# A change to a kernel

A Trainium2 kernel in raw Bass. Each change is traced through the code before it is run; then its result is given, and at the end why.

## The inputs

From the reference program:

~~~python
D_MODEL = 1024
BATCH = 1
SEQ = 512
DEPTH = 2
GRID_W = 64
CTX_LEN = 256
HEAD_DIM = 64
N_HEADS = D_MODEL // HEAD_DIM
A_HEADS = 3 * N_HEADS // 8
A_KV = 2
B_HEADS = N_HEADS // 4
C_HEADS = N_HEADS - A_HEADS - B_HEADS
C_KV = 2
MIX_WIDTH = N_HEADS * HEAD_DIM
WINDOW = 128
A_BLOCK = 128
NA_KH = 8
NA_KW = 16
NA_QCOLS = 16
NA_SLAB = NA_QCOLS + NA_KW
C_BLOCK = 128
FFN_HIDDEN = ((8 * D_MODEL + 3 * 256 - 1) // (3 * 256)) * 256
ROPE_THETA = 10000.0
EPS = 1e-6
NEG_INF = -1e30
_IN_WIDTHS = (A_HEADS * HEAD_DIM, A_KV * HEAD_DIM, A_KV * HEAD_DIM,
              B_HEADS * HEAD_DIM, B_HEADS * HEAD_DIM, B_HEADS * HEAD_DIM,
              C_HEADS * HEAD_DIM, C_KV * HEAD_DIM, C_KV * HEAD_DIM)
IN_WIDTH = sum(_IN_WIDTHS)
IN_SPLIT_POINTS = tuple(int(v) for v in np.cumsum(_IN_WIDTHS)[:-1])
kernel_name = 'hymba_style_diffusion_hybrid_block'
_drawn_inputs = setup_inputs
def setup_inputs(seed: int = 0) -> dict:
    key = jax.random.key(seed)
    ks = jax.random.split(key, 17)
    f32 = jnp.float32
    def nrm(k, shape, s):
        return jax.random.normal(k, shape, f32) * s
    return {
        'x': nrm(ks[0], (BATCH, SEQ, D_MODEL), 1.0),
        'c': nrm(ks[1], (BATCH, D_MODEL), 1.0),
        'ctx': nrm(ks[2], (BATCH, CTX_LEN, D_MODEL), 1.0),
        'c_ctx': nrm(ks[3], (D_MODEL,), 1.0),
        'w_mod': nrm(ks[4], (DEPTH, D_MODEL, 6 * D_MODEL), 0.5 * D_MODEL ** -0.5),
        'b_mod': nrm(ks[5], (DEPTH, 6 * D_MODEL), 0.01),
        'norm_attn': 1.0 + nrm(ks[6], (DEPTH, D_MODEL), 0.01),
        'norm_ffn': 1.0 + nrm(ks[7], (DEPTH, D_MODEL), 0.01),
        'w_in': nrm(ks[8], (DEPTH, D_MODEL, IN_WIDTH), D_MODEL ** -0.5),
        'qk_norm': 1.0 + nrm(ks[9], (DEPTH, 6, HEAD_DIM), 0.01),
        'sink': nrm(ks[10], (DEPTH, A_HEADS), 0.5),
        'rpb': nrm(ks[11], (DEPTH, B_HEADS, 2 * NA_KH - 1, 2 * NA_KW - 1), 0.1),
        'w_out': nrm(ks[12], (DEPTH, MIX_WIDTH, D_MODEL), MIX_WIDTH ** -0.5),
        'w_gate': nrm(ks[13], (DEPTH, D_MODEL, FFN_HIDDEN), D_MODEL ** -0.5),
        'w_up': nrm(ks[14], (DEPTH, D_MODEL, FFN_HIDDEN), D_MODEL ** -0.5),
        'w_down': nrm(ks[15], (DEPTH, FFN_HIDDEN, D_MODEL), FFN_HIDDEN ** -0.5),
    }
def setup_inputs(seed=0):
    import zlib
    import numpy as np
    out = dict(_drawn_inputs(seed))
    spreads = {}
    factors = {'b_mod': 4.519, 'norm_attn': 8.0, 'norm_ffn': 8.0, 'qk_norm': 8.0, 'sink': 8.0, 'rpb': 8.0}
    for name, (base, spread) in spreads.items():
        noise = np.random.default_rng([zlib.crc32(name.encode()), seed]).standard_normal(out[name].shape)
        drawn = base * np.exp(spread * noise) if base else spread * noise
        out[name] = __import__('jax').numpy.asarray(drawn.astype(out[name].dtype))
    for name, factor in factors.items():
        out[name] = (out[name] * factor).astype(out[name].dtype)
    return out
~~~

## The kernel

This version passes the check below. Parts that the changes do not touch are left out, as marked.

~~~python
from contextlib import ExitStack
import numpy as np
import concourse.bass as bass
from concourse import mybir
F32 = mybir.dt.float32
I32 = mybir.dt.int32
F32R = mybir.dt.float32r
F16 = mybir.dt.float16
BF16 = mybir.dt.bfloat16
ALU = mybir.AluOpType
ACT = mybir.ActivationFunctionType
AX_X = mybir.AxisListType.X
P = 128
D = 1024
KT = D // P
LAT, CTX = 512, 256
TOK = LAT + CTX
DEPTH = 2
GRID_W, ROWS = 64, 8
# ... lines 20 to 27 left out
SINK_COL = 127
# ... lines 29 to 43 left out
QKV = (
# ... lines 45 to 52 left out
N_QK = sum(w[0] != "v" for w, *_ in QKV)
O_V = [0, 0, 0, 2, 3, 1, 1, 1]
N_ROPE = sum(w in "qk" for w, *_ in QKV)
QK_UNITS = [j for j, (w, *_) in enumerate(QKV) if w[0] != "v"]
N_LOCAL = sum(w in ("kb", "qb") for w, *_ in QKV)
# ... lines 58 to 63 left out
def attention_steps(layer):
# ... lines 65 to 74 left out
    def context(o):
        for t in range(2):
            for half in range(2):
# ... lines 78 to 83 left out
                out.append(dict(group=g, q=Q_HEAD[q][half], k=K_HEAD[k][half], q0=LAT + 128 * t, k0=0, local=0,
# ... lines 85 to 117 left out
    before = [p for p in STEPS[:g] if p["layer"] == s["layer"]][-2:]
# ... lines 119 to 138 left out
    return len(s["chunks"])
def bank_order():
    out = []
    for l in range(DEPTH):
        for i in range(len(LAYER_STEPS[l]) + 4):
            if 2 <= i < len(LAYER_STEPS[l]) + 2:
                g = LAYER_STEPS[l][i - 2]
                out += [("p", upto(g, n_chunks) + c) for c in range(len(STEPS[g]["chunks"]))]
            if l == 0 and i in MOD_STEP:
                out.append(("m", MOD_STEP[i]))
    return out
# ... lines 150 to 156 stand in the diff
        at = [(nc.sbuf_base + 63) // 64 * 64]
        def place(name, shape, dt, where=None):
            size = (2 if dt in (F16, BF16) else 4) * int(np.prod(shape[1:]))
            addr = at[0] if where is None else where
            if where is None:
                at[0] += (size + 63) // 64 * 64
            return nc.alloc_sbuf_tensor_at(name, shape, dt, offset=addr)
        def sem(name):
            return stack.enter_context(nc.semaphore(name))
        x_t = place("x_t", [P, KT, TOK], F32)
        raw_w = [place(f"raw_w{i}", [P, 8, P], F32) for i in range(2)]
        split_w = [place(f"split_w{i}", [P, 2, 8, P], F32R) for i in range(2)]
# ... lines 169 to 175 stand in the diff
        window = place("window", [P, 2, P], BF16)
        columns = place("columns", [P, 3, 32], F32)
        eps = place("eps", [P, 1], F32)
        root_first = place("root_first", [P, 1], F32)
        norm_root = place("norm_root", [P, TOK // P], F32)
        norm_inv = place("norm_inv", [P, TOK // P], F32)
        q_scale = place("q_scale", [P, N_ROWS], F32)
        row_max = place("row_max", [P, 3], F32)
        score_scale = place("score_scale", [P, 3, DEPTH * 3], F32)
        v_max = place("v_max", [P, DEPTH * 4, 2], F32)
# ... lines 186 to 228 left out
        q_n = [place(f"q_n{i}", [P, LAT], F32, c0 + 6144 + i * 2048) for i in range(2)]
        q_raw = [place(f"q_raw{i}", [P, TOK], F32, c0 + 10240 + i * 3072) for i in range(2)]
        q_sin = place("q_sin", [P, LAT], F32, c0 + 16384)
# ... lines 232 to 249 left out
        acc = [stack.enter_context(nc.psum_tensor(f"acc{i}", [P, 1024], F32)) for i in range(2)]
        side = stack.enter_context(nc.psum_tensor("side", [P, 1024], F32))
        small = stack.enter_context(nc.psum_tensor("small", [P, 512], F32))
# ... lines 253 to 278 left out
        bound_step, bound_ps, act_scaled = sem("bound_step"), sem("bound_ps"), sem("act_scaled")
        hi_w, split_ready, unit_done = sem("hi_w"), sem("split_ready"), sem("unit_done")
        vec_ps, vec_ready, silu_c_ready = sem("vec_ps"), sem("vec_ready"), sem("silu_c_ready")
        masks_ready, sinks_ready = sem("masks_ready"), sem("sinks_ready")
        scale_step, rows_ready, scale_ps, scale_ready = sem("scale_step"), sem("rows_ready"), sem("scale_ps"), sem("scale_ready")
        t_ready, t_hi, t_lo = sem("t_ready"), sem("t_hi"), sem("t_lo")
        stack_in = [sem(f"stack_in{i}") for i in range(2)]
        v_step, v_scaled = sem("v_step"), sem("v_scaled")
        mod_ready, gain_ready = sem("mod_ready"), sem("gain_ready")
        xt_ps, xt_act, xt_dve = sem("xt_ps"), sem("xt_act"), sem("xt_dve")
        sq_ready, ssq_part, root_ready, inv_ready = sem("sq_ready"), sem("ssq_part"), sem("root_ready"), sem("inv_ready")
# ... lines 290 to 297 stand in the diff
        r_denom, prob_ps, prob_hi, prob_lo, o_ps, o_ready = (
            sem("r_denom"), sem("prob_ps"), sem("prob_hi"), sem("prob_lo"), sem("o_ps"), sem("o_ready"))
        o_summed = sem("o_summed")
        bias_x8, bias_ready = sem("bias_x8"), sem("bias_ready")
        ot_ps, ot_hi, ot_lo = sem("ot_ps"), sem("ot_hi"), sem("ot_lo")
        resid = sem("resid")
        silu_done, prod_done, hid_hi, hid_lo = sem("silu_done"), sem("prod_done"), sem("hid_hi"), sem("hid_lo")
        y_ps, y_act, y_dve = sem("y_ps"), sem("y_act"), sem("y_dve")
        block = stack.enter_context(nc.Block())
        def u_in(l):
            return l * (UNITS_PER_LAYER + len(ATTN_MOD))
# ... lines 309 to 332 left out
        def width(l):
            return TOK if l < DEPTH - 1 else LAT
        def parts(w):
            return [(0, 0, LAT), (1, LAT, TOK)][:1 if w == LAT else 2]
        def qk_before(j):
            return sum(w[0] != "v" for w, *_ in QKV[:j])
        def rope_before(j):
            return sum(w in "qk" for w, *_ in QKV[:j])
        def v_before(j):
            return sum(w[0] == "v" for w, *_ in QKV[:j])
        def stack_count(i):
            return sum(8 if QKV[QK_UNITS[n % N_QK]][0][0] == "k" else 4 for n in range(i % 2, i, 2))
# ... lines 345 to 347 left out
        def _(sp):
# ... lines 349 to 354 left out
                                 w_mod[0, :, D * s + n * i:D * s + n * i + n].rearrange("(k p) n -> p k n", p=P)
                                 ).then_inc(mod_start_in[i], 16)
            def load_in(l, j):
                u = u_in(l) + j
                for half in range(2):
                    c_ = QKV[j][3][half]
                    sp.dma_start(raw_w[u % 2][:, :, 64 * half:64 * half + 64],
                                 w_in[l, :, c_:c_ + 64].rearrange("(k p) n -> p k n", p=P)
                                 ).then_inc(raw_in[u % 2], 16)
            load_start(0)
            load_start(1)
# ... lines 366 to 372 stand in the diff
            sp.dma_start(sinks[:, :], bass.AP(sink.tensor, 0, [[0, P], [1, DEPTH * 6]])).then_inc(consts_in, 16)
            sp.wait_ge(xt_ps, KT)
            load_start(N_START - 1)
            n_rows = DEPTH * 4 * 15
            sp.wait_ge(zeros_set, 1)
            sp.dma_start(bias_dram.rearrange("a (b c) -> a b c", c=64), zeros[0:n_rows, :, :].broadcast_to((n_rows, 12, 64))).then_inc(zero_in, 16)
            def load_mod(n):
                ll, m = ATTN_MOD[n]
                u = u_mod(n)
                sp.wait_ge(split_ready, u - 1)
                sp.dma_start(raw_w[u % 2][:, :, :], w_mod[ll, :, P * m:P * m + P].rearrange("(k p) n -> p k n", p=P)
                             ).then_inc(raw_in[u % 2], 16)
            def inv_to_dram(l, j):
                if j not in QK_UNITS:
                    return
                i = l * N_QK + qk_before(j)
                w = TOK if QKV[j][0][0] == "k" else width(l)
# ... lines 390 to 394 left out
            def inv_from_dram(l, j):
                if j not in QK_UNITS:
                    return
                i = l * N_QK + qk_before(j)
                w = TOK if QKV[j][0][0] == "k" else width(l)
                sp.wait_ge(inv_out[i % 2], 16 * (i // 2 + 1))
                if i % N_QK < 2:
                    sp.wait_ge(scaled_ready, (2 * l + 1) * KT)
                else:
                    sp.wait_ge(q_normed, i - 1)
                for half in range(2):
                    src = bass.AP(inv_dram.tensor, (i % 2) * 2 * TOK + half * w, [[0, 64], [1, w]])
                    sp.dma_start(inv_b[i % 2][64 * half:64 * half + 64, 0:w], src).then_inc(inv_in[i % 2], 16)
            def stack_up(l, j):
                if j not in QK_UNITS:
                    return
                kind, t, _, _ = QKV[j]
                i = l * N_QK + qk_before(j)
# ... lines 413 to 424 left out
            for l in range(DEPTH):
                def load_out(j):
                    u = u_out(l) + j
                    sp.wait_ge(split_ready, ring_of[u] - 1)
                    for half in range(2):
                        rows = raw_w[u % 2][64 * half:64 * half + 64]
                        for k0, n, r0, step in ((0, 3, 192 * half, 64), (3, 2, 384 + 64 * half, 128), (5, 3, 640 + 192 * half, 64)):
                            src = bass.AP(w_out.tensor, (l * D + r0) * D + P * j, [[D, 64], [step * D, n], [1, P]])
                            sp.dma_start(rows[:, k0:k0 + n, :], src).then_inc(raw_in[u % 2], 16)
# ... lines 434 to 469 left out
                def load_bias(h, r):
                    src = bass.AP(bias_dram.tensor, ((l * 4 + h) * 15 + 7 - r) * 768, [[48, 16], [768, ROWS], [1, 48]])
                    sp.dma_start(wide[r::ROWS, h, :, :], src).then_inc(wide_in, 16)
# ... lines 473 to 484 left out
                def load_pair(f):
# ... lines 486 to 491 left out
                    for s, w in enumerate((w_gate, w_up)):
                        sp.dma_start(pair_raw[home(f)][:, s, :, :],
                                     w[l, :, f * P:f * P + P].rearrange("(k p) n -> p k n", p=P)).then_inc(pair_in[home(f)], 16)
                def load_down(ch, j):
                    u, n, f0 = u_down(l, ch) + j, CHUNKS[ch], sum(CHUNKS[:ch])
                    sp.wait_ge(split_ready, ring_of[u] - 1)
                    sp.dma_start(raw_w[u % 2][:, 0:n, :],
                                 w_down[l, f0 * P:(f0 + n) * P, P * j:P * j + P].rearrange("(k p) n -> p k n", p=P)
# ... lines 500 to 517 left out
        def _(pool):
# ... lines 519 to 521 left out
            def split(u, n):
# ... lines 523 to 526 left out
                pool.tensor_scalar(split_w[slot][:, 0, 0:n, :], raw_w[slot][:, 0:n, :], 1.0, 0.0,
                                   ALU.mult, ALU.add).then_inc(hi_w, 1)
# ... lines 529 to 531 left out
            for l in range(DEPTH):
                def rope_cos(j):
                    if not 0 <= j < 16 or QKV[j][0] not in "qk":
                        return
                    i = l * N_ROPE + rope_before(j)
                    pool.wait_ge(q_normed, l * N_QK + qk_before(j) + 1)
                    if l == 0 and i == 0:
                        pool.wait_ge(consts_in, N_CONST * 16)
                    qi = l * N_QK + qk_before(j)
                    pool.tensor_tensor(q_raw[qi % 2][:, 0:LAT], q_n[i % 2][:, :], cos[:, :], ALU.mult).then_inc(q_cos_ready, 1)
# ... lines 542 to 551 left out
                def bias_tables(h, i):
                    if h == 0 and i == 0:
                        if l == 0:
                            pool.wait_ge(consts_in, N_CONST * 16)
                        pool.wait_ge(wide_in, 16 * 4 * ROWS * (l + 1))
                        pool.wait_ge(unit_done, u_in(l) + 16)
                    if i == 0:
                        pool.tensor_scalar(wide[:, h, :, :], wide[:, h, :, :], score_scale[:, 1, 3 * l + 1:3 * l + 2], 0.0,
                                           ALU.mult, ALU.add).then_inc(bias_x8, 1)
# ... lines 561 to 566 left out
                def minus_top(g):
# ... lines 568 to 570 left out
                    pool.tensor_scalar(stat[:, 1, i:i + 1], stat[:, 0, i:i + 1], score_scale[:, 2, gi:gi + 1], SHIFT, ALU.mult,
                                       ALU.add).then_inc(neg_top, 1)
                def take_output(k):
# ... lines 574 to 578 left out
                    if k == 0:
                        pool.wait_ge(t_lo, N_QK * (l + 1))
                    r = stat[:, 3, i:i + 4].rearrange("p (s a) -> p s a", a=1).broadcast_to((P, 4, HD))
                    if k == 6 and not s["local"]:
                        for p in range(2):
                            pool.wait_ge(stack_in[p], 16 * stack_count(N_QK * (l + 1) + p))
                    if s["local"]:
                        pool.tensor_tensor(o[:, 0:4, s["o"]:s["o"] + HD], o_sum[gk % 2][:, :, :], r, ALU.mult).then_inc(o_ready, 1)
                    else:
                        pool.tensor_tensor(o[:, 4:6, s["o"]:s["o"] + 2 * HD].rearrange("p t (h d) -> p t h d", h=2),
                                           o_sum[gk % 2][:, :, :].rearrange("p (t h) d -> p t h d", h=2),
                                           r.rearrange("p (t h) d -> p t h d", h=2), ALU.mult).then_inc(o_ready, 1)
# ... lines 591 to 607 left out
                def split_pair(f, s):
# ... lines 609 to 611 left out
                    pool.tensor_scalar(raw, raw, weight_scale[:, 1, 2 * f + s:2 * f + s + 1], 0.0, ALU.mult, ALU.add
# ... lines 613 to 636 left out
        def _(pe):
            pe.wait_ge(vecs_in, N_VECS * 16)
            pe.wait_ge(ident_in, 16)
            pe.transpose(small[:, 0:P], rows_v[:, :], ident[:, :])
            pe.transpose(small[:, P:P + N_ROWS], rows_c[:, :], ident[0:N_ROWS, 0:N_ROWS]).then_inc(vec_ps, 1)
            pe.wait_ge(x_in, 16)
            pe.wait_ge(ctx_in, 16)
            for k in range(KT):
                if k >= 2:
                    pe.wait_ge(xt_act if k % 2 == 0 else xt_dve, k // 2)
                for t in range(6):
                    mm = pe.transpose(acc[k % 2][:, P * t:P * t + P], tokens[:, t, P * k:P * k + P], ident[:, :])
                mm.then_inc(xt_ps, 1)
            pe.wait_ge(rows_ready, 1)
            pe.transpose(side[:, 0:N_ROWS], rows_s[:, :], ident[0:N_ROWS, 0:N_ROWS]).then_inc(scale_ps, 1)
# ... lines 652 to 679 left out
            def first_modulations(i):
# ... lines 681 to 685 left out
                ps = acc[1][0:2, 512:1024] if i == 1 else small[0:2, :]
# ... lines 687 to 690 left out
            def turn_first_modulations(i):
# ... lines 692 to 694 left out
                for a in range(2 * START_TILES):
                    mm = pe.transpose(mod_ps[:, 2 * a:2 * a + 2], mod_rows[:, 512 * i + P * a:512 * i + P * a + P], ident[0:2, 0:2])
# ... lines 697 to 709 left out
            def spread_inverse(nu, w):
                pe.wait_ge(inv_ready, nu + 1)
                for t in range(w // P):
                    mm = pe.matmul(side[:, P * t:P * t + P], norm_inv[:, t:t + 1].broadcast_to((P, P)), ident[:, :],
                                   start=True, stop=True)
                mm.then_inc(inv_spread, 1)
            def dense_tile(slot, weights, k, n, moving, w):
                for part in (0, 1, 2):
                    for a, b in ((0, 512), (512, TOK))[:1 if w == LAT else 2]:
# ... lines 719 to 743 left out
            for l in range(DEPTH):
# ... lines 745 to 763 left out
                def after_copy(j):
                    if not 0 <= j < 16:
                        return
                    kind, t, _, _ = QKV[j]
# ... lines 768 to 770 left out
                    if kind[0] == "v":
                        pe.wait_ge(qkv_copied, l * 16 + j + 1)
                        src = raw_q[j % 3]
                        if kind == "v":
                            for i in range(6):
                                mm = pe.transpose(side[:, P * i:P * i + P], src[:, P * i:P * i + P], ident[:, :])
                        else:
                            pe.wait_ge(q_row, l * N_QK + qk_before(j))
                            for i in range(8):
                                a = ROWS * SLAB[i // 2] + P * (i % 2)
                                pe.transpose(side[:, P * i:P * i + P], src[:, a:a + P], ident[:, :])
                            for i in range(2):
                                mm = pe.transpose(mod_ps[:, 256 + P * i:256 + P * i + P], src[:, LAT + P * i:LAT + P * i + P], ident[:, :])
                        mm.then_inc(v_ps, 1)
                    else:
                        pe.wait_ge(q_sq, l * N_QK + qk_before(j) + 1)
                        if l == 0 and qk_before(j) == 0:
                            pe.wait_ge(consts_in, N_CONST * 16)
                        i = l * N_QK + qk_before(j)
# ... lines 790 to 793 left out
                            pe.wait_ge(v_ready, 4 * (l + 1))
                        for t in range(tiles):
                            c = t
                            mm = pe.matmul(mod_ps[:, c:c + tiles + 1:tiles], sq[slot][:, P * t:P * t + P],
                                           pair_ones[:, 0:P:64], start=True, stop=True)
                        mm.then_inc(q_ssq, 1)
                def turn_inv(j):
                    if not 0 <= j < 16 or QKV[j][0][0] == "v":
                        return
                    i = l * N_QK + qk_before(j)
# ... lines 804 to 817 stand in the diff
                        pe.wait_ge(split_ready, ring_of[u] + 1)
                        if j >= 2:
                            pe.wait_ge(qkv_copied, l * 16 + j - 1)
                            if QKV[j - 2][0][0] != "v":
                                pe.wait_ge(q_sq, l * N_QK + qk_before(j - 2) + 1)
                        elif l == 0:
                            pe.wait_ge(xt_act, 4)
                            pe.wait_ge(xt_dve, 4)
                        else:
                            pe.wait_ge(resid, 32 * l)
                        if j == 0:
                            pe.wait_ge(split_ready, ring_of[u] + 2)
                            dense_pair(split_w, act, TOK, in_tile)
# ... lines 831 to 837 stand in the diff
                    i = g - LAYER_STEPS[l][0]
                    if i == 0:
                        pe.wait_ge(qkv_copied, l * 16 + 15)
                        pe.wait_ge(q_sq, N_QK * (l + 1) - 1)
                    elif i == 1:
                        pe.wait_ge(qkv_copied, l * 16 + 16)
                        pe.wait_ge(q_sq, N_QK * (l + 1))
                    if g == 0:
                        pe.wait_ge(masks_ready, 1)
                    if i in (0, 1):
                        pe.wait_ge(stack_in[i], 16 * stack_count(l * N_QK + N_QK - N_LOCAL + i))
                    if s["group"] == "B" and (g == LAYER_STEPS[l][0] or STEPS[g - 1]["group"] != "B"):
                        for p in range(2):
                            pe.wait_ge(stack_in[p], 16 * stack_count(N_QK * (l + 1) + p))
# ... lines 852 to 855 left out
                    pieces = [(at_, LAT, CTX, None)]
# ... lines 857 to 872 left out
                def turn(g):
# ... lines 874 to 876 left out
                    for c, (a, b) in enumerate(s["chunks"], c0_):
                        if BANK_AT["p", c] % 3 == 2 and c - upto(LAYER_STEPS[l][0], n_chunks) < 3:
                            pe.wait_ge(q_row, N_QK * (l + 1))
                        free_bank(("p", c))
                        for t in range(a, b, P):
                            mm = pe.transpose(turned_at[BANK_AT["p", c] % 3][:, t - a:t - a + P], prob[g % 3][:, 1 + t:1 + t + P], ident[:, :])
                        mm.then_inc(prob_ps, 1)
                def weigh(g):
                    s = STEPS[g]
                    i = g - LAYER_STEPS[l][0]
                    if i == 0:
                        pe.wait_ge(v_ready, 4 * (l + 1))
                        pe.wait_ge(q_ready, N_ROPE * (l + 1))
# ... lines 890 to 893 left out
                    for t, vc in enumerate(s["v"]):
                        pe.matmul(small[:, at_:at_ + 128], prob_t[g % 4][:, 0, P * t:P * t + P], v[:, 2 * vc:2 * vc + 128],
                                  start=(t == 0), stop=False)
                        mm = pe.matmul(small[:, at_:at_ + HD], prob_t[g % 4][:, 1, P * t:P * t + P], v[:, 2 * vc:2 * vc + HD],
# ... lines 898 to 916 left out
                def outputs_to_features(m):
                    if m >= 2:
                        pe.wait_ge(ot_lo, l * KT + m - 1)
                    for t in range(n_t):
                        mm = pe.transpose((side, acc[1])[m % 2][:, P * t:P * t + P], o[:, t, P * m:P * m + P], ident[:, :])
# ... lines 922 to 942 left out
                for ch, n in enumerate(CHUNKS):
                    f0 = sum(CHUNKS[:ch])
                    pe.wait_ge(resid, 32 * l + KT * (ch + 1) - 1)
                    def late_modulation(i):
# ... lines 947 to 950 left out
                        for a in range(tiles):
                            for b in range(streams):
                                at_ = (b * tiles + a) * P
                                mm = pe.matmul(small[:, streams * a + b:streams * a + b + 1], mod_acc[i % 2][:, at_:at_ + P],
# ... lines 955 to 992 left out
            for t in range(4):
# ... lines 994 to 996 left out
                for k in range(KT):
                    mm = pe.transpose(acc[t % 2][:, P * k:P * k + P], x_t[:, k, P * t:P * t + P], ident[:, :])
                mm.then_inc(y_ps, 1)
        @block.scalar
        def _(sc):
            sc.dma_start(ident[:, :], k_ident[:, :]).then_inc(ident_in, 16)
# ... lines 1003 to 1017 left out
            def squares(nu, w, ready, between=None):
                for k in range(KT):
# ... lines 1020 to 1022 left out
                    if k == 0:
                        if nu % 2:
                            sc.wait_ge(q_normed, N_QK * (nu // 2 + 1))
# ... lines 1026 to 1029 left out
                    elif nu % 2:
                        sc.wait_ge(q_ssq, N_QK * (nu // 2 + 1))
                    elif nu:
                        sc.wait_ge(ssq_done, nu)
                    dst = sq[k % 2] if k else inv
                    sc.activation(dst[:, 0:w], x_t[:, k, 0:w], ACT.Square).then_inc(sq_ready, 1)
# ... lines 1036 to 1051 left out
            for l in range(DEPTH):
# ... lines 1053 to 1063 left out
                def take_rows(i):
                    sc.wait_ge(mod_start_done, i + 1)
                    src = acc[1][0:2, 512:1024] if i == 1 else small[0:2, :]
                    sc.activation(mod_rows[:, 512 * i:512 * i + 512], src, ACT.Copy).then_inc(mod_rows_ready, 1)
# ... lines 1068 to 1072 left out
                def take_root(j):
                    if not 0 <= j < 16 or QKV[j][0][0] == "v":
                        return
                    i = l * N_QK + qk_before(j)
                    w = TOK if QKV[j][0][0] == "k" else width(l)
                    n = 2 * w // P
                    sc.wait_ge(q_ssq, i + 1)
                    if i >= 2:
                        sc.wait_ge(q_inv, i - 1)
                    sc.activation(root_tok[i % 2][:, 0:n], mod_ps[:, 0:n], ACT.Sqrt, bias=eps[:, 0:1],
                                  scale=1.0 / HD).then_inc(q_root, 1)
                def take_row(j):
                    if not 0 <= j < 16 or QKV[j][0][0] == "v":
                        return
                    i = l * N_QK + qk_before(j)
                    n = 12 if QKV[j][0][0] == "k" else 2 * width(l) // P
                    sc.wait_ge(q_turned, i + 1)
# ... lines 1090 to 1095 stand in the diff
                    i = l * N_QK + qk_before(j)
                    w = TOK if QKV[j][0][0] == "k" else width(l)
                    sc.wait_ge(t_ready, i + 1)
                    if i >= 2:
                        sc.wait_ge(stack_in[i % 2], 16 * stack_count(i))
                    sc.activation(q_split[i % 2][:, 0, 0:w], q_raw[i % 2][:, 0:w], ACT.Copy).then_inc(t_hi, 1)
                for j in range(16):
                    take_root(j - 1)
                    if j < 16:
                        kind, t, _, _ = QKV[j]
                        slot = (u_in(l) + j) % 2
# ... lines 1107 to 1115 left out
                        if j >= 3 and QKV[j - 3][0][0] == "v":
                            sc.wait_ge(v_ps, l * 4 + v_before(j - 2))
                        elif j >= 3:
                            sc.wait_ge(q_normed, l * N_QK + qk_before(j - 2))
                        if kind == "vb":
                            sc.activation(by_col(raw[:, 0:LAT]), acc[slot][:, 0:LAT].rearrange("p (r c) -> p r c", r=ROWS), ACT.Copy, scale=vs)
                            sc.activation(raw[:, LAT:TOK], acc[slot][:, LAT:TOK], ACT.Copy, scale=vs).then_inc(qkv_copied, 1)
                        elif kind == "v":
                            sc.activation(raw[:, 0:w], acc[slot][:, 0:w], ACT.Copy, scale=vs).then_inc(qkv_copied, 1)
                        else:
                            sc.activation(raw[:, 0:w], acc[slot][:, 0:w], ACT.Copy).then_inc(qkv_copied, 1)
                        if kind[0] != "v":
                            if qk_before(j) >= 2:
                                sc.wait_ge(q_ssq, l * N_QK + qk_before(j) - 1)
                            else:
# ... lines 1131 to 1136 stand in the diff
                    i, n, gi = g - LAYER_STEPS[l][0], s["n"], 3 * l + "ABC".index(s["group"])
                    sc.wait_ge(neg_top, g + 1)
                    if i >= 3:
                        sc.wait_ge(prob_ps, upto(g - 2, n_chunks))
                    src = acc[g % 2][:, SINK_COL:SINK_COL + 1 + n] if s["sink"] else acc[g % 2][:, 0:n]
                    sc.activation(prob[g % 3][:, 1 - s["sink"]:1 + n], src, ACT.Exp, bias=stat[:, 1, i:i + 1],
                                  scale=score_scale[:, 0, gi:gi + 1], accum_out=stat[:, 2, i:i + 1]).then_inc(exps, 1)
                def take_modulation(n):
                    ps = turned_at[BANK_AT["m", n] % 3]
                    if n < len(ATTN_MOD):
                        sc.wait_ge(unit_done, u_mod(n) + 1)
# ... lines 1148 to 1176 left out
                for m in range(KT):
                    vs = v_scale[:, 4 * l + O_V[m], 1:2]
                    sc.wait_ge(ot_ps, l * KT + m + 1)
                    if m in (3, 4):
                        i = sc.activation(act[:, 0, m, 0:LAT].rearrange("p (r c) -> p c r", r=ROWS),
                                          (side, acc[1])[m % 2][:, 0:LAT].rearrange("p (c r) -> p c r", r=ROWS), ACT.Copy, scale=vs)
                        if w == TOK:
                            i = sc.activation(act[:, 0, m, LAT:TOK], (side, acc[1])[m % 2][:, LAT:TOK], ACT.Copy, scale=vs)
# ... lines 1185 to 1243 left out
        def _(ve):
# ... lines 1245 to 1247 left out
            ve.tensor_copy(vecs[:, :], small[:, 0:P + N_ROWS]).then_inc(vec_ready, 1)
# ... lines 1249 to 1252 left out
            ve.tensor_scalar(row_max[0:N_ROWS, 1:2], row_max[0:N_ROWS, 0:1], 2.0 ** -11, 2.0 ** -30, ALU.mult, ALU.max).then_inc(scale_step, 1)
# ... lines 1254 to 1257 left out
            ve.tensor_scalar(rows_s[:, :], ones[0:N_ROWS, :], row_max[0:N_ROWS, 2:3], None, ALU.mult).then_inc(rows_ready, 1)
# ... lines 1259 to 1263 left out
            def modulations(i):
# ... lines 1265 to 1272 left out
                ve.scalar_tensor_tensor(out=gain[:, 0, 0, k0:k1, :], in0=mod[:, 0, KT + k0:KT + k1, :], scalar=1.0, in1=g,
                                        op0=ALU.add, op1=ALU.mult).then_inc(gain_ready, 1)
                ve.wait_ge(gain_ready, i + 1)
            def gains(l, which):
                m0, n = KT * (1 + 3 * which), 1 if (l, which) == (1, 1) else 2
                g = vecs[:, 64 * l + 48 + KT * which:64 * l + 56 + KT * which].rearrange("p (m a) -> p m a", a=1).broadcast_to((P, KT, n))
                ve.scalar_tensor_tensor(out=gain[:, l, which, :, 0:n], in0=mod[:, l, m0:m0 + KT, 0:n], scalar=1.0, in1=g,
                                        op0=ALU.add, op1=ALU.mult).then_inc(gain_ready, 1)
# ... lines 1281 to 1286 left out
            ve.tensor_tensor(fold[:, :], ident[0:4, 0:2], ident[0:4, 2:4], ALU.add).then_inc(silu_split, 1)
# ... lines 1288 to 1294 left out
            def finish_scales():
                ve.wait_ge(consts_in, N_CONST * 16)
                ve.tensor_copy(ident16[:, :], ident[:, :])
                ve.tensor_copy(window[:, :, :], window32[:, :, :]).then_inc(masks_ready, 1)
                ve.wait_ge(scale_ready, 1)
                pairs = q_scale[:, 2 * KT:N_ROWS].rearrange("p (g s) -> p g s", s=2)
                isig = score_scale[:, 1, :].rearrange("p (g s) -> p g s", s=1)
                ve.scalar_tensor_tensor(out=isig, in0=pairs[:, :, 0:1], scalar=1.0 / SCALE, in1=pairs[:, :, 1:2],
                                        op0=ALU.mult, op1=ALU.mult).then_inc(scale_ready, 1)
# ... lines 1304 to 1306 left out
                ve.tensor_scalar(score_scale[:, 2, :], score_scale[:, 0, :], -1.0, None, ALU.mult).then_inc(scale_ready, 1)
                for l in range(DEPTH):
                    ve.tensor_scalar(sinks[:, 6 * l:6 * l + 6], sinks[:, 6 * l:6 * l + 6], score_scale[:, 1, 3 * l:3 * l + 1], None,
                                     ALU.mult).then_inc(sinks_ready, 1)
                g = vecs[:, P + 2 * KT:P + N_ROWS]
                ve.tensor_tensor(g, g, q_scale[:, 2 * KT:N_ROWS], ALU.mult).then_inc(scale_ready, 1)
                ve.wait_ge(sinks_ready, DEPTH)
                ve.wait_ge(scale_ready, 5)
            def normed(nu, l, w):
# ... lines 1316 to 1333 left out
                for k in range(KT):
# ... lines 1335 to 1341 left out
                    for b, a0_, a1_ in parts(w):
                        i = ve.scalar_tensor_tensor(out=staged[k % 2][:, a0_:a1_], in0=x_t[:, k, a0_:a1_],
                                                    scalar=gain[:, l, nu % 2, k, b:b + 1], in1=side[:, a0_:a1_],
                                                    op0=ALU.mult, op1=ALU.mult)
# ... lines 1346 to 1349 left out
            def residual(slot, xk, l, gate_tile, w):
                for b, a0_, a1_ in parts(w):
                    i = ve.scalar_tensor_tensor(out=xk[:, a0_:a1_], in0=acc[slot][:, a0_:a1_], scalar=gate_tile[:, b:b + 1],
                                                in1=xk[:, a0_:a1_], op0=ALU.mult, op1=ALU.add)
                i.then_inc(resid, 1)
            for l in range(DEPTH):
                w = width(l)
                normed(2 * l, l, TOK)
                def take_values(j):
                    if not 0 <= j < 16:
                        return
                    kind, t, grp, _ = QKV[j]
# ... lines 1362 to 1377 left out
                def inverse(j):
                    if not 0 <= j < 16 or QKV[j][0][0] == "v":
                        return
                    i = l * N_QK + qk_before(j)
                    n = 12 if QKV[j][0][0] == "k" else 2 * w // P
# ... lines 1383 to 1386 left out
                def norm_tile(j):
                    if not 0 <= j < 16 or QKV[j][0][0] == "v":
                        return
                    kind, t, grp, _ = QKV[j]
                    i = l * N_QK + qk_before(j)
# ... lines 1392 to 1400 left out
                    if wq == TOK:
                        ve.scalar_tensor_tensor(out=staged[:, LAT:TOK], in0=raw[:, LAT:TOK], scalar=g, in1=inv_[:, LAT:TOK],
                                                op0=ALU.mult, op1=ALU.mult)
                    if kind in "qk":
                        r = l * N_ROPE + rope_before(j)
                        if r >= 2:
                            ve.wait_ge(q_ready, r - 1)
                        ve.scalar_tensor_tensor(out=q_n[r % 2][:, :], in0=raw[:, 0:LAT], scalar=g, in1=inv_[:, 0:LAT],
                                                op0=ALU.mult, op1=ALU.mult).then_inc(q_normed, 1)
                    else:
                        rc = dict(r=ROWS)
                        ve.wait_ge(q_ready, l * N_ROPE + rope_before(j))
                        ve.scalar_tensor_tensor(out=staged[:, 0:LAT].rearrange("p (c r) -> p c r", **rc),
                                                in0=raw[:, 0:LAT].rearrange("p (r c) -> p c r", **rc), scalar=g,
                                                in1=inv_[:, 0:LAT].rearrange("p (r c) -> p c r", **rc),
                                                op0=ALU.mult, op1=ALU.mult).then_inc(q_normed, 1)
                        ve.wait_ge(q_normed, i + 1)
                        ve.sem_inc(t_ready, 1)
                def largest(j):
                    if not 0 <= j < 16 or QKV[j][0][0] != "v":
# ... lines 1421 to 1428 left out
                    ve.tensor_scalar(v_scale[:, i, 1:2], v_max[:, i, 0:1], 2.0 ** -14, 2.0 ** -60, ALU.mult, ALU.max).then_inc(v_step, 1)
                    ve.wait_ge(v_step, 3 * i + 3)
                    ve.reciprocal(v_scale[:, i, 0:1], v_scale[:, i, 1:2]).then_inc(v_scaled, 1)
                def round_low(j):
                    if j not in QK_UNITS:
                        return
                    i = l * N_QK + qk_before(j)
                    wq = TOK if QKV[j][0][0] == "k" else w
                    ve.wait_ge(t_hi, i + 1)
                    ve.tensor_tensor(q_split[i % 2][:, 1, 0:wq], q_raw[i % 2][:, 0:wq], q_split[i % 2][:, 0, 0:wq],
                                     ALU.subtract).then_inc(t_lo, 1)
                def rotate(j):
                    if not 0 <= j < 16 or QKV[j][0] not in "qk":
# ... lines 1442 to 1451 stand in the diff
                    ve.tensor_tensor(q_raw[i % 2][:, 0:LAT], q_raw[i % 2][:, 0:LAT], q_sin[:, :], ALU.add).then_inc(q_ready, 1)
                    ve.wait_ge(q_ready, r + 1)
                    ve.sem_inc(t_ready, 1)
                for m in range(1, 16):
                    largest(m - 1)
                    if l == 0 and m == 2:
                        finish_scales()
                    rotate(m - 4)
                    take_values(m - 2)
                    inverse(m - 2)
# ... lines 1462 to 1464 left out
                def top_of(g):
# ... lines 1466 to 1477 left out
                    src = acc[g % 2][:, SINK_COL:SINK_COL + 1 + n] if s["sink"] else acc[g % 2][:, 0:n]
                    ve.reduce_max(stat[:, 0, i:i + 1], src, AX_X).then_inc(top, 1)
                def minus_top(g):
# ... lines 1481 to 1483 left out
                    ve.tensor_scalar(stat[:, 1, i:i + 1], stat[:, 0, i:i + 1], score_scale[:, 2, gi:gi + 1], SHIFT, ALU.mult,
# ... lines 1485 to 1491 left out
                def sum_outputs(k):
# ... lines 1493 to 1499 left out
                    ve.tensor_reduce(o_sum[gk % 2][:, :, :], small[:, :].rearrange("p (s h d) -> p s d h", s=4, h=2), AX_X,
# ... lines 1501 to 1524 left out
                ve.scalar_tensor_tensor(out=halves[0], in0=ffn_gain, scalar=2.0 * D, in1=ffn_gain, op0=ALU.mult, op1=ALU.mult
                                        ).then_inc(bound_step, 1)
                ve.scalar_tensor_tensor(out=halves[1], in0=ffn_shift, scalar=2.0, in1=ffn_shift, op0=ALU.mult, op1=ALU.mult
# ... lines 1528 to 1530 left out
                def scale_activations():
# ... lines 1532 to 1536 left out
                    ve.tensor_scalar(back, act_bound[:, 0:1], 2.0 ** 50, 2.0 ** -63, ALU.mult, ALU.max).then_inc(act_scaled, 1)
# ... lines 1538 to 1540 left out
                    ve.tensor_scalar(ffn_gain, ffn_gain, scale, None, ALU.mult).then_inc(act_scaled, 1)
                    ve.tensor_scalar(ffn_shift, ffn_shift, scale, None, ALU.mult).then_inc(act_scaled, 1)
                def scale_weights(f):
# ... lines 1544 to 1548 left out
                    ve.tensor_scalar(weight_scale[:, 0, cols], weight_bits[:, :], 2.0 ** 50, 2.0 ** -63, ALU.mult, ALU.max
                                     ).then_inc(scale_back, 1)
                    ve.wait_ge(scale_back, n + 1)
                    ve.tensor_scalar(weight_scale[:, 2, cols], weight_scale[:, 0, cols], act_scale[:, l, 1:2], None, ALU.mult)
                    ve.reciprocal(weight_scale[:, 1, cols], weight_scale[:, 0, cols]).then_inc(weight_scaled, 1)
                for m in range(KT):
                    vs = v_scale[:, 4 * l + O_V[m], 1:2]
                    ve.wait_ge(ot_hi, l * KT + m + 1)
                    if m in (3, 4):
                        i = ve.scalar_tensor_tensor(out=act[:, 1, m, 0:LAT].rearrange("p (r c) -> p c r", r=ROWS),
                                                    in0=(side, acc[1])[m % 2][:, 0:LAT].rearrange("p (c r) -> p c r", r=ROWS), scalar=vs,
                                                    in1=act[:, 0, m, 0:LAT].rearrange("p (r c) -> p c r", r=ROWS).bitcast(F32),
                                                    op0=ALU.mult, op1=ALU.subtract)
                        if w == TOK:
                            i = ve.scalar_tensor_tensor(out=act[:, 1, m, LAT:TOK], in0=(side, acc[1])[m % 2][:, LAT:TOK], scalar=vs,
                                                        in1=act[:, 0, m, LAT:TOK].bitcast(F32), op0=ALU.mult, op1=ALU.subtract)
                    else:
                        i = ve.scalar_tensor_tensor(out=act[:, 1, m, 0:w], in0=(side, acc[1])[m % 2][:, 0:w], scalar=vs,
                                                    in1=act[:, 0, m, 0:w].bitcast(F32), op0=ALU.mult, op1=ALU.subtract)
# ... lines 1568 to 1579 left out
                for ch, n in enumerate(CHUNKS):
                    f0 = sum(CHUNKS[:ch])
                    def product(f):
# ... lines 1583 to 1587 left out
                        ve.scalar_tensor_tensor(out=prod[:, 0:w], in0=acc[1][:, 0:w], scalar=weight_scale[:, 2, 2 * f + 1:2 * f + 2],
                                                in1=silu_g[:, 0:w], op0=ALU.mult, op1=ALU.mult).then_inc(prod_done, 1)
# ... lines 1590 to 1594 left out
                    def add_late(i):
                        ll, m, tiles, streams = LATE[i]
                        ve.wait_ge(mod_sum, i + 1)
                        ve.tensor_tensor(mod[:, ll, m:m + tiles, 0:streams], small[:, 0:4].rearrange("p (a b) -> p a b", b=streams),
# ... lines 1599 to 1601 left out
                    def late_modulation(i):
# ... lines 1603 to 1605 left out
                        for h, (which, half) in enumerate(LATE_HALVES):
# ... lines 1607 to 1609 left out
                            for k in range(KT):
                                for b in range(streams):
# ... lines 1612 to 1617 left out
                                    if k == 0:
                                        s = ve.tensor_scalar(kw["out"], kw["in0"], kw["scalar"], None, ALU.mult)
                                    else:
                                        s = ve.scalar_tensor_tensor(**kw, in1=kw["out"], op0=ALU.mult, op1=ALU.add)
# ... lines 1622 to 1639 left out
                                add_late(len(LATE) - 3 + j // 2)
                            if j == 4:
                                ve.wait_ge(mod_late, len(LATE))
                                gains(1, 0)
                                gains(1, 1)
                        continue
                    for j in range(KT):
                        ve.wait_ge(unit_done, u_down(l, ch) + j + 1)
                        residual(j % 2, x_t[:, j, :], l, mod[:, l, 5 * KT + j, :], w)
            for t in range(1, 4, 2):
                ve.wait_ge(y_ps, t + 1)
# ... lines 1651 to 1663 stand in the diff
    cos = np.ascontiguousarray(np.cos(ang).astype(f).T[p % 32])
    sin = np.ascontiguousarray(np.sin(ang).astype(f).T[p % 32] * np.where(p % 64 < 32, f(-1), f(1))[:, None])
    i = np.arange(P)
    window = np.stack([np.where(i[None, :] >= i[:, None], 0, NEG), np.where(i[None, :] <= i[:, None], 0, NEG)], 1).astype(f)
    columns = np.zeros((P, 3, 32), f)
    for cb in (0, 1, 3):
        col = 16 * cb + p // ROWS
        first = np.clip(col - 8, 0, GRID_W - 16)
# ... lines 1672 to 1678 stand in the diff
def kernel(**inputs):
    import concourse.bacc as _bacc
    from concourse.bass_utils import run_bass_kernel_spmd as _run
    nc = _bacc.Bacc("TRN2", target_bir_lowering=False, num_devices=1)
    consts = shape_constants()
    arrays, args = {}, []
    for name in _INS + list(consts):
        a = np.ascontiguousarray(inputs[name] if name in inputs else consts[name])
        arrays[f"in_{name}"] = a
        args.append(nc.dram_tensor(f"in_{name}", a.shape, mybir.dt.from_np(a.dtype), kind="ExternalInput").ap())
    args.append(nc.dram_tensor("out_0", (1, LAT, D), F32, kind="ExternalOutput").ap())
# ... lines 1690 to 1692 left out
~~~

## The check

Each version is built for the chip and then run in the instruction-level simulator with its race detector on. The run must end, and the outputs must be finite and agree with the reference within bounds. A version can fail by a data race, a semaphore race, a deadlock, NaN or inf, wrong values, a read of memory that it has not written, or a refusal by the build. The simulator fills memory that was never written with NaN and refuses most reads of bytes that still belong to an earlier tile. The race detector takes semaphore waits and drains, with what follows from them, as order. Queue order serves between TensorE's matmuls and transposes, except in the row-tile case below; on another engine it does not order a compute instruction's write after an earlier compute instruction's read, whatever the distance. It also counts as data races, when nothing orders them, two engines on one PSUM bank and 32-partition quadrant, reads included; two matmuls from different row tiles of one tiling mode into one bank and quadrant; and two Pool instructions in which different Q7 cores both read or both write the same 16 partitions, the cores being counted from each operand's start partition. A wait on an engine's compute instruction covers its earlier compute instructions. Most reads of SBUF or PSUM bytes last written under another tensor's name are refused, padding included.

## Change 1, to the kernel above

~~~diff
--- before.py
+++ after.py
@@ -150,7 +150,7 @@
 BANKS = bank_order()
 BANK_AT = {item: i for i, item in enumerate(BANKS)}
 def trunk(nc, x, c, ctx, c_ctx, w_mod, b_mod, norm_attn, norm_ffn, w_in, qk_norm, sink, rpb, w_out,
-          w_gate, w_up, w_down, k_ident, k_pairs, k_swap, k_cos, k_sin, k_window, k_columns, out):
+          w_gate, w_up, w_down, k_ident, k_pairs, k_cos, k_sin, k_window, k_columns, out):
     inv_dram = nc.dram_tensor("inv_rows", [2, 2, TOK], F32, kind="Internal").ap()
     bias_dram = nc.dram_tensor("bias_rows", [DEPTH * 4 * 15, 16 * 48], F32, kind="Internal").ap()
     with ExitStack() as stack:
@@ -169,7 +169,6 @@
         ident16 = place("ident16", [P, P], BF16)
         ident = place("ident", [P, P], F32)
         pair_ones = place("pair_ones", [P, P], F32)
-        swap = place("swap", [P, P], F32)
         ones = place("ones", [P, P], F32)
         cos = place("cos", [P, LAT], F32)
         sin = place("sin", [P, LAT], F32)
@@ -290,8 +289,8 @@
         inv_spread = sem("inv_spread")
         scaled_ready, h_hi, h_lo = sem("scaled_ready"), sem("h_hi"), sem("h_lo")
         qkv_copied, q_sq, q_ssq, q_root, q_inv = sem("qkv_copied"), sem("q_sq"), sem("q_ssq"), sem("q_root"), sem("q_inv")
-        q_normed, q_swapped, q_cos_ready, q_sin_ready, q_ready = (
-            sem("q_normed"), sem("q_swapped"), sem("q_cos_ready"), sem("q_sin_ready"), sem("q_ready"))
+        q_normed, swap_in, q_cos_ready, q_sin_ready, q_ready = (
+            sem("q_normed"), sem("swap_in"), sem("q_cos_ready"), sem("q_sin_ready"), sem("q_ready"))
         v_ps, v_ready, v_hi = sem("v_ps"), sem("v_ready"), sem("v_hi")
         scores, biased, sink_set, top, neg_top, exps = (
             sem("scores"), sem("biased"), sem("sink_set"), sem("top"), sem("neg_top"), sem("exps"))
@@ -366,7 +365,7 @@
             load_in(0, 0)
             load_in(0, 1)
             load_start(2)
-            for dst, src in ((pair_ones, k_pairs), (swap, k_swap), (cos, k_cos), (sin, k_sin)):
+            for dst, src in ((pair_ones, k_pairs), (cos, k_cos), (sin, k_sin)):
                 sp.dma_start(dst[:, :], src[:, :]).then_inc(consts_in, 16)
             sp.dma_start(window32[:, :, :], k_window[:, :, :]).then_inc(consts_in, 16)
             sp.dma_start(columns[:, :, :], k_columns[:, :, :]).then_inc(consts_in, 16)
@@ -804,14 +803,6 @@
                     n = 12 if QKV[j][0][0] == "k" else 2 * width(l) // P
                     pe.wait_ge(q_inv, i + 1)
                     pe.transpose(mod_ps[0:n, 32:32 + P], inv_tok[i % 2][:, 0:n], ident[:, :]).then_inc(q_turned, 1)
-                def after_norm(j):
-                    if not 0 <= j < 16 or QKV[j][0] not in "qk":
-                        return
-                    i = l * N_ROPE + rope_before(j)
-                    pe.wait_ge(q_normed, l * N_QK + qk_before(j) + 1)
-                    if i >= 1:
-                        pe.wait_ge(q_sin_ready, i)
-                    pe.matmul(small[:, 0:LAT], swap[:, :], q_n[i % 2][:, :], start=True, stop=True).then_inc(q_swapped, 1)
                 for j in range(16):
                     if j < 16:
                         u = u_in(l) + j
@@ -831,7 +822,6 @@
                         elif j >= 2:
                             dense(u % 2, split_w[u % 2], 8, act, TOK if QKV[j][0][0] != "q" else width(l),
                                   lambda k: turn_inv(j - 2) if k == 4 else None)
-                    after_norm(j - 3)
                     after_copy(j - 1)
                 def score(g):
                     s = STEPS[g]
@@ -1090,6 +1080,15 @@
                     if i >= 2:
                         sc.wait_ge(inv_out[i % 2], 16 * (i // 2))
                     sc.activation(inv_row[i % 2][0:n, :], mod_ps[0:n, 32:32 + P], ACT.Copy).then_inc(q_row, 1)
+                def swap_halves(j):
+                    if not 0 <= j < 16 or QKV[j][0] not in "qk":
+                        return
+                    r = l * N_ROPE + rope_before(j)
+                    sc.wait_ge(q_normed, l * N_QK + qk_before(j) + 1)
+                    if r:
+                        sc.wait_ge(q_ready, r)
+                    for p in range(0, P, 32):
+                        sc.dma_start(q_sin[p:p + 32, :], q_n[r % 2][p ^ 32:(p ^ 32) + 32, :]).then_inc(swap_in, 16)
                 def round_high(j):
                     if j not in QK_UNITS:
                         return
@@ -1131,6 +1130,7 @@
                                 sc.wait_ge(ssq_done, 2 * l + 1)
                             sc.activation(sq[slot][:, 0:w], acc[slot][:, 0:w], ACT.Square).then_inc(q_sq, 1)
                     take_row(j - 1)
+                    swap_halves(j - 3)
                     round_high(j - 3)
                 def softmax(g):
                     s = STEPS[g]
@@ -1442,10 +1442,8 @@
                         return
                     kind, t, _, _ = QKV[j]
                     r = l * N_ROPE + rope_before(j)
-                    ve.wait_ge(q_swapped, r + 1)
-                    if r:
-                        ve.wait_ge(q_ready, r)
-                    ve.tensor_tensor(q_sin[:, :], small[:, 0:LAT], sin[:, :], ALU.mult).then_inc(q_sin_ready, 1)
+                    ve.wait_ge(swap_in, 64 * (r + 1))
+                    ve.tensor_tensor(q_sin[:, :], q_sin[:, :], sin[:, :], ALU.mult).then_inc(q_sin_ready, 1)
                     ve.wait_ge(q_sin_ready, r + 1)
                     ve.wait_ge(q_cos_ready, r + 1)
                     i = l * N_QK + qk_before(j)
@@ -1651,13 +1649,12 @@
                 ve.tensor_copy(tokens[:, t, :], acc[1][:, :]).then_inc(y_dve, 1)
 N_ROWS = 2 * KT + DEPTH * 6
 N_VECS = 4 + 3 * DEPTH
-N_CONST = 7
+N_CONST = 6
 def shape_constants():
     f = np.float32
     p = np.arange(P)
     ident = np.eye(P, dtype=f)
     pairs = (p[:, None] // 64 == p[None, :] // 64).astype(f)
-    swap = (p[:, None] == (p[None, :] ^ 32)).astype(f)
     t = np.arange(LAT)
     inv = (f(10000.0) ** (-np.arange(16, dtype=f) / f(16))).astype(f)
     ang = np.concatenate([(t // GRID_W).astype(f)[:, None] * inv, (t % GRID_W).astype(f)[:, None] * inv], 1)
@@ -1672,7 +1669,7 @@
         key = SLAB[cb] + np.arange(32)
         ok = (key[None, :] >= first[:, None]) & (key[None, :] < first[:, None] + 16)
         columns[:, VARIANT[cb]] = np.where(ok, 0, NEG)
-    return {"k_ident": ident, "k_pairs": pairs, "k_swap": swap, "k_cos": cos, "k_sin": sin.astype(f),
+    return {"k_ident": ident, "k_pairs": pairs, "k_cos": cos, "k_sin": sin.astype(f),
             "k_window": window, "k_columns": columns}
 _INS = ['x', 'c', 'ctx', 'c_ctx', 'w_mod', 'b_mod', 'norm_attn', 'norm_ffn', 'w_in', 'qk_norm', 'sink', 'rpb',
         'w_out', 'w_gate', 'w_up', 'w_down']
~~~

### Trace

1. The diff, hunk by hunk.
 - The `trunk` signature loses `k_swap`.
 - The SBUF tensor `swap` (512 bytes per partition) is no longer placed, so later addresses move down.
 - Semaphore `q_swapped` is replaced by `swap_in`; the count of semaphores is unchanged.
 - The SP constant loads go from four to three tensors in the first loop.
 - PE loses `after_norm`: waits on `q_normed` and `q_sin_ready`, a matmul into `small[:, 0:LAT]`, and its call `after_norm(j - 3)`.
 - ACT gains `swap_halves(j)`: waits on `q_normed` and `q_ready`, then four DMAs from `q_n[r % 2]` to `q_sin`, each adding 16 to `swap_in`; it is called before `round_high(j - 3)`.
 - DVE `rotate` waits on `swap_in` at `64 * (r + 1)` and multiplies `q_sin` by `sin` in place.
 - `N_CONST` goes from 7 to 6; the host constant `k_swap` is gone.

2. Constants and arguments. The loads are pair_ones, cos, sin, window32, columns, sinks: six increments of 16, which equals `N_CONST = 6`. Before, swap made seven. The dict order k_ident, k_pairs, k_cos, k_sin, k_window, k_columns equals the signature order. `ident` uses its own `ident_in`. This closes.

3. Values of the permutation. The old matmul gave out[m] = sum over p of swap[p, m] * q_n[p], nonzero at p = m ^ 32. For p = 0 the DMA copies q_n partitions 32 to 63 into q_sin 0 to 31; p = 32 takes 0 ^ start, 0 to 31; p = 64 takes 96 to 127; p = 96 takes 64 to 95. So q_sin[m] = q_n[m ^ 32], the same map. The dtype is F32 on both sides, so no cast is asked of a HWDGE queue. Partitions are dim 0 of each access pattern and rows are 2048 contiguous bytes. The values agree.

4. Overlap of the buffers. `q_n` is at c0+6144 and c0+8192, each 2048 bytes; `q_raw` spans c0+10240 to c0+16384; `q_sin` starts at c0+16384. The four are disjoint. Source and destination of a DMA do not overlap.

5. Does the DMA read finished data? `q_normed` is incremented by the DVE write of `q_n[r % 2]` for kinds q and k. The wait is `l * N_QK + qk_before(j) + 1`, the value after unit j. That is the wait the Pool `rope_cos` also uses. The write of q_n carries the increment itself, so the order is complete.

6. Does the write of `q_sin` meet an earlier reader? Readers and writers on DVE are the multiply and the add of `rotate(r - 1)`. The add increments `q_ready`; ACT waits `q_ready >= r` for r at least 1. After r adds the value is r, and the add follows the multiply through `ve.wait_ge(q_sin_ready, r + 1)`. Across layers r = l * N_ROPE + rope_before(j), so layer 1 begins with a wait on N_ROPE. For r = 0 nothing is awaited: another tenant of c0+16384 could matter, since the region is placed by hand. Previously the first writer was DVE, after the PE swap. Now the write at r = 0 needs q_normed 1, which comes after DVE ran `normed(0, ...)` and the first norm_tile. In layer 1 the region may have held attention or FFN buffers. The q_normed wait of the layer comes after `normed(2, ...)`, which needs the residuals of the layer before, and ACT itself went through the layer. The tenants' lines are left out.

7. Does a later write of `q_n` race with the DMA's read? norm_tile for r writes `q_n[r % 2]` after `ve.wait_ge(q_ready, r - 1)` for r at least 2. With r = 2 this is q_ready 1, from the add of rotate 0. That add follows `swap_in >= 64`, all four DMAs of r = 0, so their reads ended. The other kinds, qb and kb, write the latent part of `staged` after q_ready at rope_before(j), and do not touch q_n.

8. Is `swap_in` a sound count? Four DMAs share one semaphore, and the Trainium skill's DMA page warns that DMAs in flight on one semaphore can fill each other's count. The wait is for the full 64 of the group, so every one of the four must have posted its 16. The next group can start only after q_ready r, which follows the wait of the group before. No increment of group r + 1 can satisfy the wait for 64 * (r + 1) early. The semaphore race does not appear. The largest value is 64 * 2 * N_ROPE; N_ROPE is at most 16 less v tiles and local tiles. For 6 A heads plus 1 k tile and 6 C heads plus 1 k tile this is 3 + 1 + 3 + 1 = 8, so 1024.

9. Could the new waits deadlock? ACT at loop j does take_root(j-1), the copies, take_row(j-1), swap_halves(j-3), round_high(j-3). swap_halves needs q_ready r, from the previous roped unit, at most unit j-4. round_high of that previous unit, called in an earlier ACT trip, waited `t_ready`, which rotate increments only after `ve.wait_ge(q_ready, r + 1)`. So ACT has already passed q_ready r; the new wait adds nothing. The q_normed wait for unit j-3 is one that round_high(j-3) implies, since t_ready i+1 needs rotate or norm of that unit. rotate(m-4) on DVE runs after norm_tile of that unit; its swap_in wait needs only ACT's swap_halves for the unit, which precedes round_high on the same queue. The old chain needed PE at the same trip. No cycle appears.

10. What went with the removed PE block? It held the waits `q_normed` and `q_sin_ready`, and the use of `small`. Who else relied on them? PE's waits on q_normed could have ordered later PE writes. At j >= 2, dense into acc waits qkv_copied and q_sq. turn_inv writes mod_ps rows after `q_inv`; the next q_ssq matmul overwrites mod_ps columns 0 to 2*tiles, whose reader take_root is followed by q_inv in DVE. inv_tok of i is read by the transpose, and mod_ps 32:160 is read by ACT take_row; the next transpose i+1 needs q_row i, and lines 804 on show only `q_inv, i + 1`. q_inv i+1 comes from DVE after q_root i+1, which ACT issues in take_root(j-1) of a later trip than take_row; a wait on an engine's compute instruction covers its earlier compute instructions, so this is ordered without the block.

11. PE transposes into `side` and mod_ps for v units: after_copy reads raw_q and writes `side`. The writer's predecessor reader of side is DVE take_values of the previous v, or the last normed reading side. Did after_norm's q_normed order the first? For l = 0, side is read by `normed` with scaled_ready; PE dense waits h_hi or h_lo, which derive from staged. The first v unit gets `qkv_copied`, from ACT. Dense moving tiles come from h_lo, after DVE's last normed op reading side. This closes it. Between v units, take_values v_ready is awaited in the lines 768 to 770 or not; those are left out.

12. `small`: the attention writes it in `weigh`, after `q_ready, N_ROPE * (l + 1)`, still satisfied by the final adds. late_modulation is later. Fewer users of small only removes conflicts. `small` at r = 0 was also read by take_rows on ACT; no new access exists.

13. DVE operands. In place `q_sin` times `sin`, both F32 in SBUF at partition 0, is legal; exact elementwise overlap. Does DVE order after `sin` load? The old code relied on the same finish_scales wait `consts_in, N_CONST * 16` at m = 2, before rotate(0) at m = 4. The consts wait 96 covers it. The PE wait at qk_before 0 for pair_ones remains.

14. q_raw's add waits `q_cos_ready` and `q_sin_ready`, unchanged. ACT's DMA of 32 partitions has k = 16, and the skill's DMA page states that only the full count marks arrival; the code waits for it. The DMA queue of ACT also carries ident, with a different semaphore.

15. Weighing. The riskiest new access is the DMA write of q_sin over the previous unit's add; `sc.wait_ge(q_ready, r)` closes it, and `ve.wait_ge(swap_in, 64 * (r + 1))` closes the read. What stays open is the earlier tenant of c0+16384 at the start of a layer, whose lines are left out, though q_normed lies behind the residuals. The forecast is a pass.

Verdict before the run: it passes the check (chance of passing: 82 in 100).

### Result

The version deadlocked.

~~~text
DeadlockException: Deadlock detected!
simulate(): machine quiescent with 42 timeline(s) still parked — deadlock:
  core 0 I-1101: parked on SemWait { wait: SyncWait { sync_type: semaphore, id: 190, ant_name: Some("q_normed"), wait_mode: sem_ge_imm, wait_value: Some(2), wait_reg: None }, receive_overhead_ns: 35 }
  core 0 I-14815: parked on SemWait { wait: SyncWait { sync_type: semaphore, id: 116, ant_name: Some("q_turned"), wait_mode: sem_ge_imm, wait_value: Some(3), wait_reg: None }, receive_overhead_ns: 4 }
  core 0 I-17426: parked on SemWait { wait: SyncWait { sync_type: semaphore, id: 191, ant_name: Some("swap_in"), wait_mode: sem_ge_imm, wait_value: Some(64), wait_reg: None }, receive_overhead_ns: 7 }
  core 0 I-219: parked on SemWait { wait: SyncWait { sync_type: semaphore, id: 117, ant_name: Some("q_row"), wait_mode: sem_ge_imm, wait_value: Some(3), wait_reg: None }, receive_overhead_ns: 0 }
  core 0 I-2837: parked on SemWait { wait: SyncWait { sync_type: semaphore, id: 189, ant_name: Some("q_inv"), wait_mode: sem_ge_imm, wait_value: Some(3), wait_reg: None }, receive_overhead_ns: 29 }
[cut]
~~~

## Trying a fix

The message, cut after five entries, shows `swap_in` at 64 and `q_turned`, `q_row` and `q_inv` at 3, with `q_normed` at 2. Likely unit 0 is a value unit and units 1 to 3 are query or key units; QKV is left out. At m = 5, DVE `rotate(1)` waits for `swap_in` 64 before `inverse(3)`. PE `turn_inv(3)` needs that inverse's `q_inv` 3 before giving `q_turned` 3. ACT trip 4 waits for it in `take_row(3)`, placed before `swap_halves(1)`, which alone issues the DMAs. The added call's position closes the cycle; step 9 compared it only with `round_high`. The repair chosen is to issue the swap before `take_row(j - 1)`. Moving DVE's `rotate` instead would disturb its order against `take_values`, `inverse` and left-out lines.

~~~diff
--- before.py
+++ after.py
@@ -1130,6 +1130,6 @@
                                 sc.wait_ge(ssq_done, 2 * l + 1)
                             sc.activation(sq[slot][:, 0:w], acc[slot][:, 0:w], ACT.Square).then_inc(q_sq, 1)
+                    swap_halves(j - 3)
                     take_row(j - 1)
-                    swap_halves(j - 3)
                     round_high(j - 3)
                 def softmax(g):
~~~

The swap's `q_normed` wait is already met by the copy's wait for unit j - 3 in the same trip, and its `q_ready` wait by an earlier `round_high`. So `swap_halves` no longer depends on the inverse behind `rotate`, and the cycle opens. Counts and space stay unchanged. The remaining risk is a race that the deadlock hid, chiefly an earlier tenant of `q_sin` in left-out lines; the normalisation behind `q_normed` makes that unlikely. Chance of passing: 86 in 100.

The patched version passed the check.

The run confirms that issuing the four DMAs before `take_row` ends the deadlock and that no race shows behind it; the patched version was not run on a chip. The patch cures the fault and keeps the whole change; `take_row` is merely issued after those DMAs. That unit 0 is a value unit and units 1 to 3 are query or key units was inferred, since `QKV` is left out; that `inverse` gives `q_inv` was inferred too, since the end of its body is left out. Placing `rotate` below `inverse` on DVE looks possible too, but no run tested it.

## Why change 1 failed

Each engine meets its waits in queue order, so a wait holds back the waits and DMAs issued behind it on that queue; the parked waits agree with this. Before the change the swap was PE's: `after_norm(j - 3)` stood in PE's trip, one trip ahead of the `turn_inv` that needs the later inverse, so no such wait lay in front of it.

A chip run was not done. Its semaphore waits could not be satisfied either, and the Trainium skill's page on debugging hangs lists that as a cause of a hang.

The trace in hindsight. Step 9 failed. It wrote that the `swap_in` wait "needs only ACT's swap_halves for the unit, which precedes round_high on the same queue". It weighed the call after `swap_halves` and took the call before it as harmless, although it had just listed `take_row(j-1)` there.

"The old chain needed PE at the same trip" missed what that placement protected.

The left-out contents of `QKV` do not hide this. The widths give 8 roped and 4 v units. At most 4 roped units can have a v unit two places on, and at most 2 can have no unit at all two places on, so some roped unit meets the cycle in any order. The patched version needed only the order of two calls changed.

To carry over. When a producer moves to another engine's queue, follow every wait issued ahead of it there, across engines, and check that none needs work that the consumer's engine issues after its wait on that producer.
